# A change to a kernel

A Trainium2 kernel in raw Bass. Each change is traced through the code before it is run; then its result is given, and at the end why.

## The inputs

From the reference program:

~~~python
D_MODEL = 1024
BATCH = 1
SEQ = 512
DEPTH = 1
HEAD_DIM = 64
A_Q_HEADS = 8
A_KV_HEADS = 2
A_WINDOW = 128
B_GROUPS = ((128, 1), (512, 4), (2048, 16))
B_HEADS_PER_GROUP = 8
A_WIDTH = A_Q_HEADS * HEAD_DIM
B_WIDTH = B_HEADS_PER_GROUP * HEAD_DIM
N_BRANCHES = 2
N_BUCKETS = 32
MAX_DISTANCE = 1024
REL_HEADS = A_Q_HEADS + len(B_GROUPS) * B_HEADS_PER_GROUP
PROJ_SIZES = (A_WIDTH, A_KV_HEADS * HEAD_DIM, A_KV_HEADS * HEAD_DIM,
              len(B_GROUPS) * B_WIDTH, len(B_GROUPS) * B_WIDTH, len(B_GROUPS) * B_WIDTH,
              A_WIDTH, B_WIDTH, N_BRANCHES * D_MODEL)
IN_WIDTH = sum(PROJ_SIZES)
EPS = 1e-6
NEG_INF = -1e30
DEPTH_2 = 2
D_MIX = D_MODEL
A_HEADS = 4
A_WIDTH_2 = A_HEADS * HEAD_DIM
A_CHUNK = 128
B_HEADS = 8
B_DK = 64
B_DV = 64
B_WIDTH_2 = B_HEADS * B_DV
B_CONV = 4
B_CHUNK = 64
C_HEADS = 4
C_DK = 32
C_DV = 64
C_KEY = C_HEADS * C_DK
C_WIDTH = C_HEADS * C_DV
C_RANK = 16
C_TAU = 16.0
C_CHUNK = 64
D_FF = 2816
EPS_2 = 1e-5
def setup_inputs(seed=0):
    out = dict(first_inputs(seed))
    for name, value in second_inputs(seed + 1).items():
        if name != "x":
            out[name + "_2"] = value
    return out
def setup_inputs(seed=0):
    import zlib
    import numpy as np
    out = dict(_drawn_inputs(seed))
    spreads = {}
    factors = {'norm_gain': 8.0,
     'q_norm_a': 8.0,
     'k_norm_a': 8.0,
     'q_norm_b': 8.0,
     'k_norm_b': 8.0,
     'sink_a': 8.0,
     'b_merge': 8.0,
     'sgu_ln_g_2': 8.0,
     'sgu_ln_b_2': 58.326,
     'sgu_b_2': 3.52,
     'gdn_norm_g_2': 2.719,
     'gla_gate_up_2': 3.661,
     'gla_gate_b_2': 8.0,
     'gla_norm_g_2': 5.053}
    for name, (base, spread) in spreads.items():
        noise = np.random.default_rng([zlib.crc32(name.encode()), seed]).standard_normal(out[name].shape)
        drawn = base * np.exp(spread * noise) if base else spread * noise
        out[name] = jnp.asarray(drawn.astype(out[name].dtype))
    for name, factor in factors.items():
        out[name] = (out[name] * factor).astype(out[name].dtype)
    return out
~~~

## The kernel

This version passes the check below. Parts that the changes do not touch are left out, as marked.

~~~python
from contextlib import ExitStack
from itertools import chain
import numpy as np
import concourse.bass as bass
from concourse import mybir
F32 = mybir.dt.float32
F32R = mybir.dt.float32r
ALU = mybir.AluOpType
ACT = mybir.ActivationFunctionType
AXX = mybir.AxisListType.X
P = 128
TOK = 512
# ... lines 13 to 20 left out
CH = 64
NCH = TOK // CH
PAIRS = 4
# ... lines 24 to 70 left out
def slots():
    steps = [(6, 7), (8, 9), (10, 11)] + [(12 + 3 * i, 13 + 3 * i, 14 + 3 * i) for i in range(13)]
    share, last = {}, {0: -5, 1: -5, 2: -4, 3: -3, 4: -2, 5: -1}
    for n, tiles in enumerate(steps):
# ... lines 75 to 77 left out
        for j, w in size:
            u = 8 * n + min(7, int(8 * (at + w / 2) / total))
            share[u] = share.get(u, 0) + 1
            last[j] = u
# ... lines 82 to 84 left out
    last[TILES - 1] = UNITS + 2
    return share, last
# ... lines 87 to 111 left out
def const_columns():
# ... lines 113 to 126 left out
    put("upper64", i <= j)
# ... lines 128 to 145 left out
CONST_AT, CONSTS = const_columns()
NC = CONSTS.shape[1]
# ... lines 148 to 152 left out
PAIR_DVE = 9
SIGNALS = {
# ... lines 155 to 167 left out
    "first_params_in": "first block's parameters",
# ... lines 169 to 178 left out
    "ln_shift": "the mean of the first four tiles",
# ... lines 180 to 185 left out
    "half_hi": "ScalarE has rounded the first half of the chunk after a norm",
# ... lines 187 to 194 left out
    "conv_first": "first tap (ScalarE)",
# ... lines 196 to 206 left out
    "gla_half": "TensorE: scores, then outputs of the first two heads",
# ... lines 208 to 245 left out
    "tile_done": "the first tile of a chunk of the first block is in PSUM",
# ... lines 247 to 256 left out
    "stat_pad": "columns behind the last group's maxima and sums are set",
# ... lines 258 to 265 left out
    "merge_gate": "sigmoid of a chunk's first tile",
# ... lines 267 to 271 left out
    "pair_turned": "the first step's entries transposed in PSUM",
    "pair_dve": "VectorE's steps",
    "pair_act": "ScalarE's",
    "pair_pool": "GpSimd's",
# ... lines 276 to 278 left out
    "level_x": "X = (L masked) T in PSUM",
# ... lines 280 to 282 left out
    "level_l": "masked L",
# ... lines 284 to 294 left out
def program(nc, stream, pk, sg, consts, bias_consts, rel, p1, x_in, out):
    with ExitStack() as ctx:
# ... lines 297 to 318 left out
        const = sb("cst", 196, [P, NC])
# ... lines 320 to 324 left out
        pT = sb("pT", 136, [P, PAIRS, NCH, CH])
        LT = sb("LT", 144, [P, PAIRS, NCH, CH])
        Tm = sb("Tm", 152, [P, PAIRS, NCH, CH])
        TT = sb("TT", 160, [P, PAIRS, NCH, CH])
        tmp = sb("tmp", 168, [P, 6, TOK])
# ... lines 330 to 361 left out
        ps = nc.alloc_psum_tensor("ps", [P, 8, TOK], F32)
# ... lines 363 to 365 left out
        nwT, u_own = Tm, LT
# ... lines 367 to 401 left out
        def C(name):
            a, w = CONST_AT[name]
            return const[:, a:a + w]
        sel = C("sel").rearrange("p (a b) -> p a b", a=PAIRS)
        seln = C("seln").rearrange("p (a b) -> p a b", a=2)
        head_mean2 = C("head_mean").rearrange("p (b i) -> p b i", b=2)[:, :, 0]
        def bc(v, n=NCH):
            return v.unsqueeze(1).to_broadcast([P, n, v.shape[1]])
        def col(v):
            return v.unsqueeze(2).to_broadcast([P, v.shape[1], CH])
        def chunks(v):
            return v.rearrange("p (c t) -> p c t", t=CH)
# ... lines 414 to 437 left out
        def norm_columns(l, pe, g, tiles, bank, src):
            for t in range(tiles):
                pe.wait_ge(s["head_square"], l * NORMED + FIRST[g] + t + 1)
                for m in range(4):
                    c = 16 * g + 8 * t + 2 * m
                    mm = nc.tensor.matmul(ps[:, bank, c:c + 2], tmp[:, src + t, m * P:(m + 1) * P], head_mean2, start=True, stop=True)
            mm.then_inc(s["head_ms"], 1)
        def norm_spread(l, pe, g, t, bank):
            pe.wait_ge(s["head_rstd"], l * GROUPS + g + 1)
            for m in range(4):
                for b in range(2):
                    c = 16 * g + 8 * t + 2 * m + b
                    mm = nc.tensor.matmul(ps[64 * b:64 * b + 64, bank, m * P:(m + 1) * P], ncol[:, 1, c:c + 1].to_broadcast([P, 64]), C("ident"), start=True, stop=True)
            mm.then_inc(s["head_spread"], 1)
        def norm_rows(l, pe, g):
            pe.wait_ge(s["head_square"], l * NORMED + FIRST[g] + 4)
            for a, m in enumerate(ROW_SLOTS):
                mm = nc.tensor.matmul(ps[32 * a:32 * a + 32, 5, :], C("head_rows"), tmp[:, m, :], start=True, stop=True)
            mm.then_inc(s["head_ms"], 1)
        def row_spread(l, pe, g, a, bank):
            nc.tensor.matmul(ps[:, bank, :], sel[32 * a:32 * a + 8, 0, :], tmp[32 * a:32 * a + 8, 0, :], start=True, stop=True).then_inc(s["head_spread"], 1)
        def row_roots(l, act, g):
            act.wait_ge(s["head_ms"], l * GROUPS + g + 1)
            nc.scalar.activation(tmp[:, 0, :], ps[:, 5, :], ACT.Sqrt, scale=64.0, bias=eps_col("eps_l2")).then_inc(s["head_std"], 1)
        def row_reciprocals(l, dve, g):
            dve.wait_ge(s["head_std"], l * GROUPS + g + 1)
            nc.vector.reciprocal(tmp[:, 0, :], tmp[:, 0, :]).then_inc(s["head_rstd"], 1)
        def norm_squares(l, act, g, tiles, dst):
            if g:
                act.wait_ge(s["head_ms"], l * GROUPS + g)
            for t, tile in enumerate(tiles):
                nc.scalar.activation(tmp[:, dst + t, :], tile, ACT.Square).then_inc(s["head_square"], 1)
# ... lines 470 to 485 left out
        def between(l, pe, j, q):
# ... lines 487 to 502 left out
            if at in ((7, 2), (7, 3)):
                pe.wait_ge(*((s["gla_dve"], l * 16 + 6) if q == 2 else (s["gla_half"], l * 2 + 1)))
                for c in range(NCH):
                    for h in (0, 1) if q == 2 else (2, 3):
                        a = 256 * (h // 2) + c // 2 * CH
                        mm = te.matmul(ps[64 * (c % 2):64 * (c % 2) + 64, 6 + h % 2, a:a + CH], tmp[32 * h:32 * h + 32, 1, c * CH:(c + 1) * CH],
# ... lines 509 to 519 left out
            if at == (8, 2):
                pe.wait_ge(s["gla_dve"], l * 16 + 7)
                pe.sem_inc(s["apart_pe"], 1)
                for t in range(4):
                    mm = te.transpose(ps[:, 5, t * P:(t + 1) * P], cqk[:, 1, t * P:(t + 1) * P], C("ident"))
# ... lines 525 to 585 left out
        def in_products_act(l, act, round_chunk):
            ac = nc.scalar
            into = {IN_AU: (au, ACT.Gelu_apprx_tanh), IN_AV: (av, ACT.Gelu_apprx_tanh), IN_CR: (cr, ACT.Silu)}
            for j in range(IN_Z):
# ... lines 590 to 607 left out
                if j == IN_CR:
                    act.wait_ge(s["gla_dve"], l * 16 + 3)
                    ac.activation(tmp[:, 0, :], bcum[:, :], ACT.Exp, scale=1 / 16).then_inc(s["gla_gate_act"], 1)
                    ac.activation(tmp[:, 1, :], bcum[:, :], ACT.Exp, scale=-1 / 16).then_inc(s["gla_gate_act"], 1)
                    ac.activation(gtA[:, :], chunks(bcum[:, :])[:, :, 63], ACT.Exp, scale=1 / 16).then_inc(s["gla_gate_act"], 1)
                    act.wait_ge(s["gla_dve"], l * 16 + 4)
                    ac.activation(tmp[:, 2, :], tmp[:, 2, :], ACT.Exp, scale=1 / 16).then_inc(s["gla_gate_act"], 1)
# ... lines 615 to 637 left out
        def gates_act(l, act):
# ... lines 639 to 642 left out
            ac.activation(tmp[32:40, 3, :], rows[32:40, :], ACT.Abs, bias=params[32:40, PK_DT:PK_DT + 1]).then_inc(s["gate_act"], 1)
# ... lines 644 to 646 left out
            ac.activation(tmp[32:40, 3, :], tmp[32:40, 3, :], ACT.Exp, scale=-1.0).then_inc(s["gate_act"], 1)
# ... lines 648 to 651 left out
            ac.activation(tmp[32:40, 3, :], tmp[32:40, 3, :], ACT.Ln, bias=1.0).then_inc(s["gate_act"], 1)
            ac.activation(decay_sum[0:8, :], rows[0:8, :], ACT.Sigmoid).then_inc(s["gate_act"], 1)
        def in_products_dve(l, dve, rest_chunk):
            ve = nc.vector
            a0 = l * 16
            for j in range(IN_Z):
# ... lines 658 to 705 left out
                if c == 1:
                    dve.wait_ge(s["gla_pe"], l * 4 + 1)
                    up4 = C("upper64").unsqueeze(1).to_broadcast([P, 4, CH])
# ... lines 709 to 721 left out
        def gates_dve(l, dve):
# ... lines 723 to 729 left out
            ve.tensor_tensor_scan(bcum[:, :], C("keep"), la[:, :], 0.0, ALU.mult, ALU.add).then_inc(s["gla_dve"], 1)
            dve.wait_ge(s["gla_dve"], a0 + 3)
            ve.tensor_tensor(chunks(tmp[:, 2, :]), chunks(bcum[:, :])[:, :, 63].unsqueeze(2).to_broadcast([P, NCH, CH]), chunks(bcum[:, :]),
# ... lines 733 to 736 left out
            ve.tensor_tensor(rows[32:40, :], rows[32:40, :], tmp[32:40, 3, :], ALU.add).then_inc(s["gate_dve"], 1)
# ... lines 738 to 740 left out
            ve.tensor_tensor_scan(decay_sum[32:40, :], C("keep")[32:40, :], rows[32:40, :], 0.0, ALU.mult, ALU.add).then_inc(s["gate_dve"], 1)
        def decayed_qk(l, dve):
# ... lines 743 to 745 left out
            ve.scalar_tensor_tensor(out=cqk[:, 0, :], in0=cqk[:, 0, :], scalar=32.0 ** -0.5, in1=tmp[:, 0, :], op0=ALU.mult, op1=ALU.mult).then_inc(s["gla_dve"], 1)
            ve.tensor_tensor(tmp[:, 1, :], tmp[:, 1, :], cqk[:, 1, :], ALU.mult).then_inc(s["gla_dve"], 1)
            dve.wait_ge(s["gla_gate_act"], l * 7 + 7)
            dve.wait_ge(s["gla_dve"], a0 + 6)
            ve.tensor_tensor(cqk[:, 1, :], cqk[:, 1, :], tmp[:, 2, :], ALU.mult).then_inc(s["gla_dve"], 1)
# ... lines 751 to 787 left out
                dve.wait_ge(s["gla_dve"], a0 + 9 + c)
            ve.memset(exp_a[0:1, 1:2], 0.0).then_inc(s["gla_dve"], 1)
        TURNED = (3, 0, 0, 1)
        V_BANK = (1, 1, 2, 3)
        K_BANK = (5, 4, 6, 7)
        def mixer_pe(l, pe, chunk_q, out_early):
            te = nc.tensor
            d0 = l * PAIR_DVE * PAIRS
            def pair(pr):
                if pr:
                    pe.wait_ge(s["pair_dve"], d0 + (pr - 1) * PAIR_DVE + 5)
                else:
                    pe.wait_ge(s["head_normed"], l * NORMED + 8)
                pe.sem_inc(s["apart_pe"], 1)
                for c in range(NCH):
                    for b in (0, 64):
                        te.matmul(ps[b:b + 64, 4, c * CH:(c + 1) * CH], kT[b:b + 64, pr, c * CH:(c + 1) * CH],
                                  qT[b:b + 64, pr, c * CH:(c + 1) * CH], start=True, stop=True)
                if pr:
                    pe.wait_ge(s["pair_act"], l * 8 + pr * 2 - 1)
                    pe.wait_ge(s["pair_dve"], d0 + (pr - 1) * PAIR_DVE + 7)
                else:
                    pe.wait_ge(s["head_normed"], l * NORMED + 10)
                    pe.wait_ge(s["head_std"], l * GROUPS + 3)
                    pe.sem_inc(s["apart_pe"], 1)
                te.matmul(ps[:, 5, :], sel[32:40, pr, :], decay_sum[32:40, :], start=True, stop=True)
                te.matmul(ps[:, 6, :], sel[0:8, pr, :], decay_sum[0:8, :], start=True, stop=True)
                for c in range(NCH):
                    for b in (0, 64):
                        mm = te.matmul(ps[b:b + 64, 7, c * CH:(c + 1) * CH], kT[b:b + 64, pr, c * CH:(c + 1) * CH],
                                       kT[b:b + 64, pr, c * CH:(c + 1) * CH], start=True, stop=True)
                mm.then_inc(s["pair_ps"], 1)
            def turned(pr):
                pe.wait_ge(s["pair_dve"], d0 + pr * PAIR_DVE + 8)
                pe.sem_inc(s["apart_pe"], 1)
                for c in range(NCH):
                    for b in (0, 64):
                        mm = te.matmul(ps[b:b + 64, TURNED[pr], c * CH:(c + 1) * CH], tmp[b:b + 64, 4 + pr % 2, c * CH:(c + 1) * CH],
                                       C("eye64")[b:b + 64, :], start=True, stop=True)
                mm.then_inc(s["pair_turned"], 1)
            def by_token(src, pr, bank):
                for c in range(NCH):
                    for b in (0, 64):
                        mm = te.matmul(ps[b:b + 64, bank, c * CH:(c + 1) * CH], src[b:b + 64, pr, c * CH:(c + 1) * CH],
                                       C("eye64")[b:b + 64, :], start=True, stop=True)
                mm.then_inc(s["by_token_ps"], 1)
            def first_t_done(pr):
                pe.wait_ge(s["pair_dve"], d0 + (pr + 1) * PAIR_DVE + 3)
            def z_tile(j, t):
                if t == 0:
                    pe.wait_ge(evac[j % 2], n_evac(l, j % 2, OFF_IN) + j // 2)
                chunk_q(l, OFF_IN, j, j % 2, lambda q: between(l, pe, j, q), tiles=(t,))
            z_tile(IN_Z, 0)
            pair(0)
            z_tile(IN_Z, 1)
            pair(1)
            pe.wait_ge(evac[1], n_evac(l, 1, OFF_IN) + IN_Z // 2)
            turned(0)
            z_tile(IN_Z + 1, 0)
            pair(2)
            pe.wait_ge(evac[0], n_evac(l, 0, OFF_IN) + IN_Z // 2 + 1)
            turned(1)
            pe.wait_ge(s["conv_silu"], l * 6 + 6)
            pe.sem_inc(s["apart_pe"], 1)
            by_token(vT, 0, V_BANK[0])
            first_t_done(0)
            z_tile(IN_Z + 1, 1)
            pair(3)
            first_t_done(1)
            turned(2)
            pe.wait_ge(s["by_token_sb"], l * 8 + 1)
            pe.sem_inc(s["apart_pe"], 1)
            by_token(vT, 1, V_BANK[1])
            pe.wait_ge(evac[1], n_evac(l, 1, OFF_IN) + IN_Z // 2 + 1)
            pe.sem_inc(s["apart_pe"], 1)
            for pr in (2, 3):
                by_token(vT, pr, V_BANK[pr])
            for pr, ready in ((0, (s["pair_act"], l * 8 + 7)), (1, (s["pair_dve"], d0 + 3 * PAIR_DVE + 5)), (2, (s["pair_dve"], d0 + 3 * PAIR_DVE + 6)), (3, (s["pair_dve"], d0 + 3 * PAIR_DVE + 7))):
                pe.wait_ge(*ready)
                pe.sem_inc(s["apart_pe"], 1)
# ... lines 868 to 878 stand in the diff
                    for c in range(NCH):
                        for b in (0, 64):
                            mm = te.matmul(ps[b:b + 64, pr, c * CH:(c + 1) * CH], tmp[b:b + 64, pr, c * CH:(c + 1) * CH],
# ... lines 882 to 887 stand in the diff
                    pe.wait_ge(s["level_t"], l * LV_DVE + lev * 8 + (pr + 7 if last and pr >= 2 else 2 * pr + 6))
                    pe.sem_inc(s["apart_pe"], 1)
                    for a, (lt, rt) in enumerate(((TT, Xb), (Xb, TT))):
                        if a or not last:
                            for c in range(NCH):
                                for b in (0, 64):
# ... lines 894 to 900 stand in the diff
            pe.wait_ge(s["factored"], (l + 1) * 3 * PAIRS)
            pe.sem_inc(s["apart_pe"], 1)
            for pr in range(PAIRS):
                for c in range(NCH):
                    for b in (0, 64):
                        mm = te.matmul(ps[b:b + 64, pr, c * CH:(c + 1) * CH], bk[b:b + 64, pr, c, :], TT[b:b + 64, pr, c, :], start=True, stop=True)
                mm.then_inc(s["wu_ps"], 1)
            for pr in range(PAIRS):
                for c in range(NCH):
                    for b in (0, 64):
                        mm = te.matmul(ps[b:b + 64, 4 + pr, c * CH:(c + 1) * CH], TT[b:b + 64, pr, c, :], vN[b:b + 64, pr, c, :], start=True, stop=True)
                mm.then_inc(s["wu_ps"], 1)
            pe.wait_ge(s["w_sb"], l * 4 + 4)
            HEADS = [(pr, b) for pr in range(PAIRS) for b in (0, 64)]
            for c in range(NCH):
                st = state[:, c % 2]
                pe.wait_ge(s["rec_state"], l * 9 + c + 1)
                pe.sem_inc(s["apart_pe"], 1)
                for pr, b in HEADS:
                    mm = te.matmul(ps[b:b + 64, 0, pr * CH:(pr + 1) * CH], nwT[b:b + 64, pr, c, :], st[b:b + 64, pr, :], start=True, stop=True)
                mm.then_inc(s["rec_u"], 1)
                if c >= 2:
                    pe.wait_ge(s["rec_out_sb"], l * 8 + c - 1)
                    pe.sem_inc(s["apart_pe"], 1)
                out_at = [ps[b:b + 64, 1 + c % 2, pr * CH:(pr + 1) * CH] for pr, b in HEADS]
                for dst, (pr, b) in zip(out_at, HEADS):
                    te.matmul(dst, st[b:b + 64, pr, :], qT[b:b + 64, pr, c * CH:(c + 1) * CH], start=(pr == 0), stop=False)
                next(out_early)
                pe.wait_ge(s["rec_unew"], l * 8 + c + 1)
                pe.sem_inc(s["apart_pe"], 1)
                for pr, b in HEADS:
                    mm = te.matmul(ps[b:b + 64, 3, pr * CH:(pr + 1) * CH], kN[b:b + 64, pr, c, :], unew[b:b + 64, pr, :], start=True, stop=True)
                mm.then_inc(s["rec_increment"], 1)
                for dst, (pr, b) in zip(out_at, HEADS):
                    mm = te.matmul(dst, unew[b:b + 64, pr, :], pT[b:b + 64, pr, c, :], start=False, stop=(pr == PAIRS - 1))
                mm.then_inc(s["rec_out"], 1)
                next(out_early)
        def mixer_act(l, act, round_chunk):
            ac = nc.scalar
            d0 = l * PAIR_DVE * PAIRS
            n = c_no(l, OFF_IN)
            def pair(pr):
                late = pr > 0
                act.wait_ge(s["pair_dve"], d0 + pr * PAIR_DVE - late + 2)
                ac.activation(tmp[:, 1, :], ps[:, 5, :], ACT.Exp).then_inc(s["pair_act"], 1)
                act.wait_ge(s["pair_dve"], d0 + pr * PAIR_DVE - late + 3)
                ac.activation(tmp[:, 2, :], tmp[:, 2, :], ACT.Exp).then_inc(s["pair_act"], 1)
            def gate(j):
                p = j % 2
                act.wait_ge(s["chunk_used"], n + j + 1)
                ac.activation(zs[:, 2 * p:2 * p + 2, :], ps[:, 2 * p:2 * p + 2, :], ACT.Silu).then_inc(evac[p], 1)
            def by_token(dst, pr, m, bank):
                act.wait_ge(s["by_token_ps"], l * 8 + m + 1)
                ac.activation(dst[:, pr], chunks(ps[:, bank, :]), ACT.Copy).then_inc(s["by_token_sb"], 1)
            pair(0)
            gate(IN_Z)
            round_chunk(n + IN_Z + 2, 0)
            pair(1)
            pair(2)
            by_token(vN, 0, 0, V_BANK[0])
            gate(IN_Z + 1)
            pair(3)
            mix_hi(l, act, ((0, au[:, 0, :], "spatial_done", 1), (1, au[:, 1, :], "spatial_done", 2), (6, cr[:, 0, :], "gla_done", 1), (7, cr[:, 1, :], "gla_done", 2)))
            for pr in range(1, PAIRS):
                by_token(vN, pr, pr, V_BANK[pr])
            for pr in range(PAIRS):
                act.wait_ge(s["mixed_lo"], l * 8 + pr + 1)
                by_token(kN, pr, 4 + pr, K_BANK[pr])
            act.wait_ge(s["pair_dve"], d0 + PAIR_DVE * PAIRS)
            ac.activation(gtot[:, :, :], glast[:, :, :], ACT.Exp).then_inc(s["factor_act"], 1)
            ac.activation(egN[:, :, :], gN[:, :, :], ACT.Exp).then_inc(s["factor_act"], 1)
            act.wait_ge(s["factor_dve"], l * 2 + 1)
            ac.activation(kdN[:, :, :], kdN[:, :, :], ACT.Exp).then_inc(s["factor_act"], 1)
            round_chunk(n + IN_Z + 3, 1)
            with act.Fori(0, 5) as lev:
                for pr in range(PAIRS):
                    act.wait_ge(s["level_x"], l * 20 + lev * 4 + pr + 5)
                    act.wait_ge(s["level_tx"], l * 20 + lev * 4 + pr + 1)
                    ac.activation(Xb[:, pr, :, :], chunks(ps[:, pr, :]), ACT.Copy).then_inc(s["level_x_sb"], 1)
            for pr in range(PAIRS):
                act.wait_ge(s["wu_ps"], l * 8 + pr + 1)
                ac.activation(nwT[:, pr, :, :], chunks(ps[:, pr, :]), ACT.Copy, scale=-1.0).then_inc(s["w_sb"], 1)
            for c in range(NCH):
                act.wait_ge(s["rec_out"], l * 8 + c + 1)
                ac.activation(oT[:, :, c * CH:(c + 1) * CH], ps[:, 1 + c % 2, 0:256].rearrange("p (a t) -> p a t", t=CH), ACT.Copy).then_inc(s["rec_out_sb"], 1)
            act.wait_ge(s["rec_out_sb"], l * 8 + 8)
            act.wait_ge(s["rec_state"], l * 9 + 9)
            norm_squares(l, act, 3, [oT[:, pr, :] for pr in range(PAIRS)], 1)
            norm_roots(l, act, 3, 4, 2, 1.0, eps_col("eps2"))
            mix_hi(l, act, [(2 + pr, oT[:, pr, :], "delta_done", pr + 1) for pr in range(PAIRS)])
        def mix_hi(l, act, tiles):
            act.wait_ge(s["chunk_used"], c_no(l, OFF_OUT))
            for k, src, name, n in tiles:
                act.wait_ge(s[name], l * {"spatial_done": 2, "delta_done": 4, "gla_done": 2}[name] + n)
                nc.scalar.activation(xh[:, k, :], src, ACT.Copy).then_inc(s["mixed_hi"], 1)
        def mix_rest(l, pool, tiles, n0):
            for m, (k, src) in enumerate(tiles):
                pool.wait_ge(s["mixed_hi"], l * 8 + n0 + m + 1)
                nc.gpsimd.tensor_tensor(xl[:, k, :], src, xh[:, k, :].bitcast(F32), ALU.subtract).then_inc(s["mixed_lo"], 1)
        def mixer_pool(l, pool):
            gp = nc.gpsimd
            for j in range(IN_Z):
                rest(pool, c_no(l, OFF_IN) + j + 2, j % 2)
                if j == 2:
                    pool.wait_ge(s["spatial_params_in"], l * 16 + 16)
                    gp.tensor_tensor(sgw, sgw, C("upper128").unsqueeze(1).to_broadcast([P, 4, P]), ALU.mult).then_inc(s["spatial_pool"], 1)
                if j == 6:
                    pool.wait_ge(s["spatial_dve"], l * 16 + 13)
                    gp.tensor_tensor(av[:, :, :], av[:, :, :], sgp[:, SG_G:SG_G + 256].unsqueeze(1).to_broadcast([P, 4, 256]), ALU.mult).then_inc(s["spatial_pool"], 1)
                    pool.wait_ge(s["spatial_pool"], l * 3 + 2)
                    gp.tensor_tensor(av[:, :, :], av[:, :, :], sgp[:, SG_B:SG_B + 256].unsqueeze(1).to_broadcast([P, 4, 256]), ALU.add).then_inc(s["spatial_pool"], 1)
            for pr in range(PAIRS):
# ... lines 1013 to 1022 stand in the diff
                    pool.wait_ge(s["level_x"], l * 20 + lev * 4 + pr + 1)
                    pool.sem_inc(s["apart_pool"], 1)
                    gp.tensor_tensor(chunks(tmp[:, pr, :]), LT[:, pr], bc(const[:, lev * 64 + a0:lev * 64 + a0 + 64]), ALU.mult).then_inc(s["level_l"], 1)
# ... lines 1026 to 1033 stand in the diff
                gp.tensor_tensor(bk[:, lev], kN[:, lev], by_token(bgN, lev), ALU.mult).then_inc(s["factored"], 1)
                gp.tensor_tensor(vN[:, lev], vN[:, lev], by_token(bN, lev), ALU.mult).then_inc(s["factored"], 1)
                pool.wait_ge(s["factored"], l * 3 * PAIRS + 3 * lev + 2)
                gp.tensor_tensor(kN[:, lev], kN[:, lev], by_token(kdN, lev), ALU.mult).then_inc(s["factored"], 1)
            masks(PAIRS)
            for j in (IN_Z, IN_Z + 1):
                rest(pool, c_no(l, OFF_IN) + j + 2, j % 2)
            mix_rest(l, pool, [(2 + pr, oT[:, pr, :]) for pr in range(PAIRS)], 4)
        def mixer_dve(l, dve):
            ve = nc.vector
            d0 = l * PAIR_DVE * PAIRS
            def first_t(pr):
                dve.wait_ge(s["pair_turned"], l * 4 + pr + 1)
                ve.tensor_tensor(Tm[:, pr], bc(C("eye64")), chunks(ps[:, TURNED[pr], :]), ALU.subtract).then_inc(s["pair_dve"], 1)
            for pr in range(PAIRS):
                late = pr > 0
                e0 = d0 + pr * PAIR_DVE - late
                a1 = l * 8 + pr * 2
                R, bR, kk, qk = (chunks(ps[:, m, :]) for m in (5, 6, 7, 4))
                def done(n):
                    dve.wait_ge(s["pair_dve"], e0 + n)
                dve.wait_ge(s["pair_ps"], l * 4 + pr + 1)
                ve.tensor_tensor(chunks(tmp[:, 0, :]), R, col(gN[:, :, pr]), ALU.subtract).then_inc(s["pair_dve"], 1)
                ve.tensor_copy(glast[:, :, pr], R[:, :, 63]).then_inc(s["pair_dve"], 1)
                done(1)
                if pr:
                    dve.wait_ge(s["pair_act"], a1)
                ve.tensor_scalar(tmp[:, 2, :], tmp[:, 0, :], 0.0, None, ALU.min).then_inc(s["pair_dve"], 1)
                if pr:
                    first_t(pr - 1)
                dve.wait_ge(s["pair_act"], a1 + 1)
                ve.tensor_tensor(qT[:, pr, :], qT[:, pr, :], tmp[:, 1, :], ALU.mult).then_inc(s["pair_dve"], 1)
                dve.wait_ge(s["pair_act"], a1 + 2)
                ve.tensor_tensor(pT[:, pr], qk, chunks(tmp[:, 2, :]), ALU.mult).then_inc(s["pair_dve"], 1)
                ve.tensor_tensor(chunks(tmp[:, 3, :]), chunks(tmp[:, 2, :]), bR, ALU.mult).then_inc(s["pair_dve"], 1)
                done(6 + late)
                ve.tensor_tensor(LT[:, pr], chunks(tmp[:, 3, :]), kk, ALU.mult).then_inc(s["pair_dve"], 1)
                done(7 + late)
                if pr >= 2:
                    dve.wait_ge(s["pair_pool"], (l * PAIRS + pr) * 2 - 2)
                ve.tensor_tensor(chunks(tmp[:, 4 + pr % 2, :]), LT[:, pr], bc(C("upT1")), ALU.mult).then_inc(s["pair_dve"], 1)
                if pr == 0:
# ... lines 1076 to 1082 stand in the diff
            dve.wait_ge(s["factor_act"], l * 3 + 2)
            ve.tensor_tensor(bgN[:, :, :], bN[:, :, :], egN[:, :, :], ALU.mult).then_inc(s["factor_dve"], 1)
            def level(lev, last):
                for pr in range(PAIRS):
                    dve.wait_ge(s["level_tx"], l * 20 + lev * 4 + pr + 5)
                    for a, M in enumerate((Tm, TT)):
                        if a or not last:
                            ve.tensor_tensor(M[:, pr], M[:, pr], chunks(ps[:, 4 + 2 * (pr % 2) + a, :]), ALU.subtract).then_inc(s["level_t"], 1)
            with dve.Fori(0, 4) as lev:
                level(lev, False)
            level(4, True)
            for pr in range(PAIRS):
                dve.wait_ge(s["wu_ps"], l * 8 + 4 + pr + 1)
                ve.tensor_copy(u_own[:, pr, :, :], chunks(ps[:, 4 + pr, :])).then_inc(s["u_sb"], 1)
            dve.wait_ge(s["u_sb"], l * 4 + 4)
            for c in range(NCH):
                dve.wait_ge(s["rec_u"], l * 8 + c + 1)
                if c:
                    dve.wait_ge(s["rec_out"], l * 8 + c)
                ve.tensor_tensor(unew[:, :, :], u_own[:, :, c, :], ps[:, 0, 0:256].rearrange("p (a t) -> p a t", t=CH), ALU.add).then_inc(s["rec_unew"], 1)
                dve.wait_ge(s["rec_state"], l * 9 + c + 1)
                if c:
                    dve.wait_ge(s["rec_decayed"], l * 8 + c)
                ve.tensor_tensor(tmp[:, 0, 0:256].rearrange("p (a t) -> p a t", t=CH), state[:, c % 2], gtot[:, c, :].unsqueeze(2).to_broadcast([P, PAIRS, CH]),
                                 ALU.mult).then_inc(s["rec_decayed"], 1)
                dve.wait_ge(s["rec_decayed"], l * 8 + c + 1)
                dve.wait_ge(s["rec_increment"], l * 8 + c + 1)
                ve.tensor_tensor(state[:, (c + 1) % 2], tmp[:, 0, 0:256].rearrange("p (a t) -> p a t", t=CH), ps[:, 3, 0:256].rearrange("p (a t) -> p a t", t=CH),
                                 ALU.add).then_inc(s["rec_state"], 1)
            norm_reciprocals(l, dve, 3, 4)
            for pr in range(PAIRS):
                norm_apply(l, dve, 3, pr, oT[:, pr, :], params[:, PK_GN:PK_GN + 1], 1)
                dve.wait_ge(s["head_normed"], l * NORMED + 10 + pr + 1)
                ve.tensor_tensor(oT[:, pr, :], oT[:, pr, :], zs[:, pr, :], ALU.mult).then_inc(s["delta_done"], 1)
        def view(v, r):
            return v.rearrange("p (l r) -> p r l", r=r)
        def own(v, r):
            return v.rearrange("p (r l) -> p r l", r=r)
        def tiled(v, r):
            return view(v, r) if r == 4 else v.rearrange("p (a l) -> p a l", l=P)
        def back(v):
            return v.rearrange("p (a l) -> p a l", l=P)[:, :, ::-1]
        def gate_tile(i):
            return zg[:, i, :] if i < 6 else zg_far[:, i - 6, :]
        def unit(u):
            n, h, i = u // 8, 2 * (u // 8 % 4) + u % 2, u % 8 // 2
            return n, ORDER[n // 4], h, i
        def key_tiles(g, i):
            return [j for j in (i - 1, i, i + 1) if 0 <= j < 4] if WIDE[g] else [i]
        def norm_bank(m):
            return 2 + m % 2 if m < 2 else 2
        def probs_bank(v):
            return (6, 3)[v % 2]
        def bias_of(g, h, i):
            if not WIDE[g]:
                return (bias_near, bias_far)[g == 3][:, h, :]
            a = P if i == 0 else 0
            return bias_wide[:, h, a:a + P * len(key_tiles(g, i))]
        def rest(pool, n, p):
            pool.wait_ge(s["chunk_hi"], n + 1)
            pool.wait_ge(s["chunk_lo"], n)
            nc.gpsimd.tensor_tensor(wl[:, p, :], raw[:, p, :], wh[:, p, :].bitcast(F32), ALU.subtract).then_inc(s["chunk_lo"], 1)
        def block1_pool(pool):
            gp = nc.gpsimd
            pool.dma_start(rel_table[0:32, :], rel).then_inc(s["rel_in"], 16)
            pool.dma_start(params1[:, :], p1).then_inc(s["first_params_in"], 16)
            for k in range(KT):
                pool.wait_ge(s["h_tile_hi"], k + 1)
                gp.tensor_tensor(xl[:, k, :], h_new[:, k % 4, :], xh[:, k, :].bitcast(F32), ALU.subtract).then_inc(s["h_tile_lo"], 1)
            pool.wait_ge(s["bias_row"], 2)
            for o in range(2):
                pool.dma_start(bias_dram[2 * o:2 * o + 2].rearrange("g h r -> (g h) r"), bias_rows[0:16, o, :]).then_inc(s["bias_dram"], 16)
            pool.wait_ge(s["bias_dram"], 32)
            def toeplitz(g, dst, m):
                src = bass.AP(bias_dram_t, g * 8 * 512, [[1, P], [512, 8], [1, m]])
                return pool.dma_start(dst[:, :, 0:m], src)
            toeplitz(0, bias_wide, 384).then_inc(s["bias_wide"], 16)
            toeplitz(2, bias_near, P).then_inc(s["bias_near"], 16)
            toeplitz(3, bias_far, P).then_inc(s["bias_far"], 16)
            for n in range(2, MERGE0 + 2):
# ... lines 1163 to 1166 left out
            for pr in range(PAIRS):
                pool.wait_ge(s["y_weighted"], 4 * pr + 4)
                gp.tensor_tensor(group_out[:, 1, pr, :], group_out[:, 1, pr, :], group_out[:, 2, pr, :], ALU.add).then_inc(s["y_sum"], 1)
                pool.wait_ge(s["y_sum"], 2 * pr + 1)
                gp.tensor_tensor(group_out[:, 1, pr, :], group_out[:, 1, pr, :], group_out[:, 3, pr, :], ALU.add).then_inc(s["y_sum"], 1)
                for b in range(2):
                    k = 2 * pr + b
                    pool.wait_ge(s["y_hi"], k + 1)
                    gp.tensor_tensor(yl[:, 4 * b + pr, :], group_out[:, b, pr, :], yh[:, 4 * b + pr, :].bitcast(F32), ALU.subtract).then_inc(s["y_lo"], 1)
            for f in range(4):
                pool.wait_ge(s["merge_hi"], f + 1)
                gp.tensor_tensor(merge_l[:, 2 * f:2 * f + 2, :], merge[:, 4, :, :], merge_h[:, 2 * f:2 * f + 2, :].bitcast(F32), ALU.subtract).then_inc(s["merge_lo"], 1)
            for k in range(KT):
                pool.wait_ge(s["x1_hi"], k + 1)
                gp.tensor_tensor(xl[:, k, :], x[:, k, :], xh[:, k, :].bitcast(F32), ALU.subtract).then_inc(s["x_parts"], 1)
# ... lines 1182 to 1296 left out
        def block1_dve(dve, rest_chunk):
# ... lines 1298 to 1319 left out
            def normed(m):
                kind, a = tile_kind(QK[m])
                first = a < 4
# ... lines 1323 to 1325 left out
                if kind == "q":
                    f = cols[:, 3:4] if first else cols[:, 4:5]
                else:
                    f = params1[:, P1_QN + 1:P1_QN + 2] if first else params1[:, P1_QN + 3:P1_QN + 4]
# ... lines 1330 to 1434 left out
        def block1_pe(pe):
# ... lines 1436 to 1444 left out
            for t in range(4):
                mm = te.matmul(ps[:, 7, t * P:(t + 1) * P], rms[:, 1, t:t + 1].to_broadcast([P, P]), C("ident"), start=True, stop=True)
# ... lines 1447 to 1505 left out
            def head_mean(m):
# ... lines 1507 to 1509 left out
                te.matmul(ps[:, norm_bank(m), :], C("head_mean"), bsq[:, m % 2, :], start=True, stop=True).then_inc(s["qk_ms"], 1)
            def statistics():
# ... lines 1512 to 1516 left out
                for kind, src in enumerate((maxima, sums_of)):
                    for g in range(4):
                        for i in range(4):
                            dst = ps[32 * i:32 * i + 32, 4 + kind, g * P:(g + 1) * P]
                            if VIEW[g] == 1:
                                c = 32 * g + 8 * i
                                mm = te.matmul(dst, src[:, c:c + 32], C("flip"), start=True, stop=True)
                            else:
                                for r in range(4):
                                    c = 32 * g + 8 * r
                                    mm = te.matmul(dst.rearrange("p (l r) -> p r l", r=4)[:, r], src[:, c:c + 32], C("flip")[:, 32 * i:32 * i + 32], start=True, stop=True)
# ... lines 1528 to 1538 left out
            for q in range(SLOTS + 2):
# ... lines 1540 to 1557 left out
                if 1 <= q < SLOTS + 1:
# ... lines 1559 to 1561 left out
                    for v in two:
# ... lines 1563 to 1566 left out
                        for a in range(len(key_tiles(g, i))):
                            mm = te.transpose(ps[:, probs_bank(v), a * P:(a + 1) * P], probs[:, v % 3, a * P:(a + 1) * P], C("ident"))
# ... lines 1569 to 1641 left out
        def _(sp):
            for m in range(4):
                sp.dma_start(x[:, 2 * m:2 * m + 2, :], x_in[:, 2 * m:2 * m + 2, :]).then_inc(s[f"x_in{m}"], 16)
            sp.dma_start(const[:, :], consts).then_inc(s["consts_in"], 16)
# ... lines 1646 to 1648 left out
            with sp.Fori(1, N_CHUNKS // 2) as i:
# ... lines 1650 to 1658 left out
        def _(pool):
            gp = nc.gpsimd
            def hidden_rest(l, w, i):
                n = l * 22 + w * 11 + i + 1
                pool.wait_ge(s["hidden_hi"], n)
                gp.tensor_tensor(hl[:, bass.ds(i * 2, 2), :], hidden[:, :, :], hh[:, bass.ds(i * 2, 2), :].bitcast(F32), ALU.subtract).then_inc(s["hidden_lo"], 1)
            def down_rests(l, off):
                with pool.Fori(0, KT - 1) as f:
# ... lines 1667 to 1671 left out
            with pool.Fori(0, LAYERS) as l:
                pool.wait_ge(s["x_parts"], l * 24 + 8)
                pool.dma_start(params[:, :], pk[bass.ds(l, 1)].rearrange("a p n -> (a p) n")).then_inc(s["layer_params_in"], 16)
                with pool.Fori(0, UP // 2) as i:
# ... lines 1676 to 1682 left out
                with pool.Fori(0, UP // 2) as i:
# ... lines 1684 to 1687 left out
        def _(act):
# ... lines 1689 to 1732 left out
            def down(l, w, off):
                def evicted(k):
                    act.wait_ge(evac[1], n_evac(l, 1, off) + k + 1)
                with act.Fori(0, 5) as f:
# ... lines 1737 to 1752 left out
            with act.Fori(0, LAYERS) as l:
                act.wait_ge(s["layer_params_in"], l * 16 + 16)
                with act.Fori(0, UP // 2) as i:
# ... lines 1756 to 1777 left out
                with act.Fori(0, UP // 2) as i:
# ... lines 1779 to 1781 left out
        def _(dve):
# ... lines 1783 to 1811 left out
            def down(l, w, off):
                with dve.Fori(0, 2) as i:
# ... lines 1814 to 1836 left out
            def norm(l, w, last):
# ... lines 1838 to 1851 left out
                rest_half(last, 0)
# ... lines 1853 to 1860 left out
                dve.wait_ge(s["chunk_lo"], last)
                rest_half(last, 1)
# ... lines 1863 to 1881 left out
            with dve.Fori(0, LAYERS) as l:
                dve.wait_ge(s["chunk_lo"], c_no(l, OFF_UP1) + 2)
                dve.sem_inc(s["apart_dve"], 1)
                with dve.Fori(0, UP // 2) as i:
# ... lines 1886 to 1926 left out
                with dve.Fori(0, UP // 2) as i:
# ... lines 1928 to 1933 left out
        def _(pe):
# ... lines 1935 to 1993 left out
            def down(l, w, off):
                with pe.Fori(0, 2) as i:
# ... lines 1996 to 2011 left out
            def shift(l, w):
                pe.wait_ge(s["z_sum"], z_no(l, w) + 5)
                te.matmul(shift_ps, C("feat_mean"), zacc[:, :], start=True, stop=True).then_inc(s["ln_shift"], 1)
            def by_token(m, v, first, last):
                for t in range(4):
                    mm = te.matmul(col_ps[:, 4 * m + t:4 * m + t + 1], v[:, t * P:(t + 1) * P], C("feat_mean")[:, 0:1], start=first and m == 0 and t == 0, stop=last and m == 1 and t == 3)
# ... lines 2018 to 2023 left out
            def busy(n):
                for _ in range(n):
                    te.matmul(shift_ps[:, 0:P], C("ident"), C("feat_mean"), start=True, stop=True)
# ... lines 2027 to 2037 left out
            def norm(l, w):
# ... lines 2039 to 2045 left out
                for m, dst, name, ready in ((0, mean_ps, "ln_mean", 1), (3, rstd_ps, "ln_rstd", 4)):
                    pe.wait_ge(s["ln_column"], n * 4 + ready)
                    for t in range(4):
                        mm = te.matmul(dst[:, t * P:(t + 1) * P], lncol[:, m, t:t + 1].to_broadcast([P, P]), C("ident"), start=True, stop=True)
# ... lines 2050 to 2072 left out
            pe.sem_inc(s["level_x"], 4)
            pe.sem_inc(s["level_tx"], 4)
            block1_pe(pe)
            with pe.Fori(0, LAYERS) as l:
                first_two(l, OFF_UP1, normed(l, 0))
                with pe.Fori(1, UP // 2) as i:
# ... lines 2079 to 2139 left out
                with pe.Fori(1, UP // 2) as i:
# ... lines 2141 to 2245 left out
~~~

## The check

Each version is built for the chip and then run in the instruction-level simulator with its race detector on. The run must end, and the outputs must be finite and agree with the reference within bounds. A version can fail by a data race, a semaphore race, a deadlock, NaN or inf, wrong values, a read of memory that it has not written, or a refusal by the build. The simulator fills memory that was never written with NaN and refuses most reads of bytes that still belong to an earlier tile. The race detector takes semaphore waits and drains, with what follows from them, as order. Queue order serves between TensorE's matmuls and transposes, except in the row-tile case below; on another engine it does not order a compute instruction's write after an earlier compute instruction's read, whatever the distance. It also counts as data races, when nothing orders them, two engines on one PSUM bank and 32-partition quadrant, reads included; two matmuls from different row tiles of one tiling mode into one bank and quadrant; and two Pool instructions in which different Q7 cores both read or both write the same 16 partitions, the cores being counted from each operand's start partition. A wait on an engine's compute instruction covers its earlier compute instructions. Most reads of SBUF or PSUM bytes last written under another tensor's name are refused, padding included.

## Change 1, to the kernel above

~~~diff
--- before.py
+++ after.py
@@ -868,11 +868,13 @@
                 by_token(kT, pr, K_BANK[pr])
             pe.wait_ge(s["by_token_sb"], l * 8 + 2)
             turned(3)
-            pe.wait_ge(s["pair_dve"], d0 + PAIR_DVE * PAIRS)
+            pe.wait_ge(s["pair_dve"], d0 + PAIR_DVE * PAIRS - 1)
             pe.wait_ge(s["by_token_sb"], l * 8 + 4)
             pe.sem_inc(s["apart_pe"], 1)
-            def level(lev, last):
+            def level(lev, last, first=False):
                 for pr in range(PAIRS):
+                    if first and pr == 3:
+                        pe.wait_ge(s["pair_dve"], d0 + PAIR_DVE * PAIRS)
                     pe.wait_ge(s["level_l"], l * 20 + lev * 4 + pr + 1)
                     pe.wait_ge(s["level_t"], l * LV_DVE + lev * 8 + 2 * pr + 1)
                     pe.sem_inc(s["apart_pe"], 1)
@@ -882,6 +884,8 @@
                                            Tm[b:b + 64, pr, c, :], start=True, stop=True)
                     mm.then_inc(s["level_x"], 1)
                 for pr in range(PAIRS):
+                    if first and pr == 3:
+                        pe.wait_ge(s["pair_pool"], l * 2 * PAIRS + 7)
                     if pr < 2:
                         pe.wait_ge(s["by_token_sb"], l * 8 + 6 + 2 * pr)
                     pe.wait_ge(s["level_x_sb"], l * 20 + lev * 4 + pr + 1)
@@ -894,7 +898,8 @@
                                     mm = te.matmul(ps[b:b + 64, 4 + 2 * (pr % 2) + a, c * CH:(c + 1) * CH], lt[b:b + 64, pr, c, :],
                                                    rt[b:b + 64, pr, c, :], start=True, stop=True)
                     mm.then_inc(s["level_tx"], 1)
-            with pe.Fori(0, 4) as lev:
+            level(0, False, True)
+            with pe.Fori(1, 4) as lev:
                 level(lev, False)
             level(4, True)
             pe.wait_ge(s["level_t"], l * LV_DVE + 8 + LV_DVE)
@@ -1013,10 +1018,13 @@
                 d0 = l * PAIR_DVE * PAIRS + pr * PAIR_DVE
                 if pr == 3:
                     mix_rest(l, pool, ((0, au[:, 0, :]), (1, au[:, 1, :]), (6, cr[:, 0, :]), (7, cr[:, 1, :])), 0)
-                pool.wait_ge(s["pair_dve"], d0 + 5)
-                gp.tensor_tensor(pT[:, pr], pT[:, pr], bc(C("upper64")), ALU.mult).then_inc(s["pair_pool"], 1)
+                if pr < 3:
+                    pool.wait_ge(s["pair_dve"], d0 + 5)
+                    gp.tensor_tensor(pT[:, pr], pT[:, pr], bc(C("upper64")), ALU.mult).then_inc(s["pair_pool"], 1)
                 pool.wait_ge(s["pair_dve"], d0 + 8)
                 gp.tensor_tensor(TT[:, pr], bc(C("eye64")), chunks(tmp[:, 4 + pr % 2, :]), ALU.subtract).then_inc(s["pair_pool"], 1)
+                if pr == 3:
+                    gp.tensor_tensor(pT[:, pr], pT[:, pr], bc(C("upper64")), ALU.mult).then_inc(s["pair_pool"], 1)
             a0 = CONST_AT["upT2"][0]
             def masks(lev):
                 for pr in range(PAIRS):
@@ -1026,8 +1034,9 @@
             def by_token(v, pr):
                 return v[:, :, pr].unsqueeze(2).to_broadcast([P, NCH, CH])
             for lev in range(PAIRS):
-                masks(lev)
-                if lev == 0:
+                if lev:
+                    masks(lev)
+                else:
                     pool.wait_ge(s["by_token_sb"], l * 8 + 8)
                     pool.wait_ge(s["factor_dve"], l * 2 + 2)
                     pool.wait_ge(s["factor_act"], l * 3 + 3)
@@ -1076,7 +1085,15 @@
                     dve.wait_ge(s["head_normed"], l * NORMED + 10)
                     for a in range(2):
                         ve.tensor_tensor(cr[:, a, :], cr[:, a, :], oA[:, a, :], ALU.mult).then_inc(s["gla_done"], 1)
+            first = CONST_AT["upT2"][0]
+            def mask(pr):
+                dve.wait_ge(s["level_x"], l * 20 + pr + 1)
+                ve.tensor_tensor(chunks(tmp[:, pr, :]), LT[:, pr], bc(const[:, first:first + 64]), ALU.mult).then_inc(s["level_l"], 1)
+            mask(0)
+            mask(1)
             first_t(PAIRS - 1)
+            mask(2)
+            mask(3)
             ve.memset(state[:, 0], 0.0).then_inc(s["rec_state"], 1)
             k0 = l * 2
             ve.tensor_tensor(kdN[:, :, :], glast[:, :, :], gN[:, :, :], ALU.subtract).then_inc(s["factor_dve"], 1)
~~~

### Trace

1. Hunks in order.
   - PE: the wait on `pair_dve` before `level` drops from d0+36 to d0+35. `level` gains `first`, which waits for d0+36 at pr 3.
   - PE: in the second half of the first level, pr 3 waits for `pair_pool` l*8+7.
   - PE: level 0 is unrolled, and `pe.Fori(1, 4)` follows.
   - Pool: for pr 3, the `TT` write now comes before the `pT` mask.
   - Pool: `masks(0)` is gone; `masks(1..4)` stay.
   - DVE: four `mask(pr)` instructions write `tmp[:, 0..3, :]` from `LT` and increment `level_l`. Two stand before `first_t(3)` and two after.

2. Count of `pair_dve` (PAIR_DVE = 9). Pair 0 gives eight increments: difference 1, copy 2, min 3, qT 4, pT 5, tmp3 6, LT 7, tmp4 8. Pairs 1 to 3 give nine each, with `first_t(pr-1)` as the fourth. After pair 3 the value is d0+8+27 = d0+35, and `first_t(3)` makes it d0+36. The lowered wait therefore covers everything except `first_t(3)`. The masks do not touch this semaphore, so the count is intact.

3. Do the DVE masks overwrite tiles that are still being read? At pr 3, e0 = d0+26, and `done(7 + late)` waits for d0+34, the `LT` write. That covers the min (reads tmp 0), qT (reads tmp 1), pT and the bR product (read tmp 2), and the `LT` product (reads tmp 3). ScalarE's writes of tmp 1 and tmp 2 are covered by the waits on `pair_act` a1+1 and a1+2. The upT1 product after it touches tmp 5 only. `LT[:, 0..3]` is complete at d0+34 as well. The new operands are SBUF fp32 on VectorE, which is legal, and `first` names the same upT2 columns as Pool's `a0`. No hazard here.

4. Wait values of the masks. `pe.sem_inc(s["level_x"], 4)` gives a base of 4, and each layer adds 20. `mask(pr)` asks for l*20+1 to l*20+4, which holds at the start of every layer. The masks can therefore run before any PE work of level 0. This gives no deadlock, but these waits add no order after the PE work just before level 0.

5. `level_l` now has two incrementing engines. Could Pool's first mask of lev 1 satisfy PE's wait for DVE's mask(1)? Before `masks(1)`, Pool runs `pool.wait_ge(s["factor_dve"], l * 2 + 2)`. That increment is `bgN`, which follows mask(3) on DVE, so the four DVE increments precede all of Pool's. At a layer's end PE has waited for l*20+20 in its last level, and DVE's next-layer masks come after that through `level_tx`. The counts keep one meaning.

6. PE, first half of level 0, bank by bank. The destination is `ps[b:b + 64, pr, ...]`, so pr 0 writes bank 0, pr 1 bank 1, pr 2 bank 2 and pr 3 bank 3. Who else still uses these banks? ScalarE's reads of V_BANK (1, 1, 2, 3) end at `by_token_sb` l*8+4, which PE waits for. The remaining reader is `first_t(3)`, which reads `ps[:, TURNED[3], :]`. With `TURNED = (3, 0, 0, 1)` that is bank 1, all 128 partitions.

7. Is PE's pr 1 write to bank 1 ordered after that read?
   - PE runs `turned(3)` into bank 1 and increments `pair_turned`. It then waits for d0+35 and `by_token_sb` l*8+4, neither of which contains `first_t(3)`.
   - At pr 0 it waits for `level_l` l*20+1 (mask(0)) and writes bank 0.
   - At pr 1 it waits for `level_l` l*20+2. That is mask(1), which DVE issues before `first_t(PAIRS - 1)`.
   - The other wait is `level_t` l*LV_DVE+3. Each layer adds 4*8+4 = 36, and the wait after the levels asks for 8+LV_DVE more than l*LV_DVE, so the base is 8 and 3 is already reached. Where the base is incremented is left out, but a value this low cannot name an instruction of this layer.
   - The new guard `if first and pr == 3` stands two pairs later.

   Nothing orders the matmuls into bank 1 after DVE's read of bank 1. Before the change, d0+36 supplied that order. In time, DVE starts the read once `pair_turned` arrives while PE has only the sixteen matmuls of pr 0 to pass, so the accesses can overlap. The Trainium skill's PSUM page treats a TensorE write against a VectorE read in one bank and quadrant as a collision. Here the bytes are the same too, so `Tm[:, 3]` could also be wrong.

8. pr 2 and pr 3 of that half. mask(2) increments `level_l` to l*20+3 after `first_t(3)` in DVE order, so the order exists there. `Tm[:, 3]` is read only after d0+36. `Tm[:, 0..2]` come from first_t(0..2), all below d0+35.

9. `TT` in the second half, since Pool's masks no longer carry its order. For pr 0, PE waits for `by_token_sb` l*8+6. ScalarE reaches that only after `mixed_lo` l*8+2, which Pool increments in `mix_rest` at pr 3, after TT[0], TT[1] and TT[2]. For pr 3, `pair_pool` l*8+7 is now the `TT[3]` write: six increments from pairs 0 to 2, then TT. The late `pT[:, 3]` mask is the eighth and precedes Pool's `factored` increments, which PE awaits before the recurrence. Closed.

10. Later trips. For lev 1, Pool waits for `level_x` l*20+5+pr, which is PE's level 0 matmul of pr reading DVE's tile, so the overwrite of `tmp[:, pr]` is ordered. `pe.Fori(1, 4)` runs levels 1 to 4 only if its upper bound is inclusive. The passing form `Fori(0, 4)` plus `level(4, True)`, against ScalarE's five trips of `Fori(0, 5)`, shows that it is exclusive: levels 1, 2 and 3, then 4. The total stays 20 increments of `level_x` and `level_tx`.

11. Weighing. No cycle of waits and no unwritten read appears, and the shared `level_l` holds. The one fault is in step 7: the pr 1 matmuls of level 0 write PSUM bank 1 while `first_t(3)` may still be reading it, with no wait between them. A detector that works from waits should see it on the first layer whatever the timing. The forecast is a data race on PSUM bank 1 between TensorE and VectorE.

Verdict before the run: it fails with a data race (chance of passing: 4 in 100).

### Result

The version failed with a data race.

~~~text
PsumBankConflict: PSUM bank conflict (core 0): PE WRITE(ps) and the earlier DVE READ(ps) both use PSUM bank 1, partitions 0-31, and nothing orders them: the earlier instruction is DVE instruction #795 and engine PE is only synchronized with DVE instructions through #794.
Prior Instruction I-4628 : DVE TensorTensor wait:S[pair_turned]>=R[DVE_tmp_4583] out=[dt.float32@Tm_71_set+1536:[[2048, 128], [1, 512]]] in=[dt.float32@cst_64_set+384:[[2216, 128], [0, 8], [1, 64]], dt.float32@ps_set+512:[[4096, 128], [1, 512]]] op=AluOpType.subtract  update:S[pair_dve]++1
Current Instruction I-11592 :  PE Matmult out=[dt.float32@ps_set+512:[[4096, 64], [1, 64]]] in=[dt.float32@Tm_71_set+512:[[2048, 64], [1, 64]], dt.float32@tmp_73_set+512:[[3072, 64], [1, 64]]] start_tensor_calc=True stop_tensor_calc=True tile_size=(64, 64) tile_position=(0, 0) 
~~~

## Trying a fix

Step 7 found this. The message's PE Matmult at ps_set+512 is pr 1 of level 0 in bank 1. The DVE TensorTensor writing Tm_71_set+1536 is `first_t(3)`, instruction #795; `mask(1)`, at #794, is the last one PE knows. The d0+36 wait must stand at pr 1.

~~~diff
--- before.py
+++ after.py
@@ -874,5 +874,5 @@
             def level(lev, last, first=False):
                 for pr in range(PAIRS):
-                    if first and pr == 3:
+                    if first and pr == 1:
                         pe.wait_ge(s["pair_dve"], d0 + PAIR_DVE * PAIRS)
                     pe.wait_ge(s["level_l"], l * 20 + lev * 4 + pr + 1)
~~~

At pr 1 PE now waits for d0+36, the increment of `first_t(3)`, before it writes bank 1; pr 3's read of `Tm[:, 3]` stays covered. No count changes. No cycle arises: `first_t(3)` needs only `pair_turned` from `turned(3)`, and the two masks before it pass on earlier `level_x` counts. pr 0 still starts on the lowered wait. The remaining risk is an ordering lost with Pool's removed masks in a left-out part, which looks small. Chance of passing: 91 in 100.

The patched version passed the check.

The run confirms that the d0+36 wait at pr 1 orders the bank 1 write, and the check found no second fault; the patched version was not run on a chip. The patch cures the fault. It gives up only the overlap of pr 1's first-half products with `first_t(3)`, which was the fault, and keeps pr 0's. The products of pr 2 and pr 3 already followed `first_t(3)`, since `mask(2)` comes after it on DVE. Issuing `mask(1)` after `first_t(PAIRS - 1)` on DVE is another place to mend; it was not run.

## Why change 1 failed

The rule that decides the case comes from the PSUM page of the Trainium skill: two engines in one bank and quadrant collide, and the hardware does not arbitrate. Before the change, PE waited for d0+36 ahead of any level, so each write of a level followed the last `first_t`.

A chip would be at risk too. Here PE also overwrites the very bytes that `Tm[:, 3]` is made from.

The trace in hindsight. Step 7 decided it, and it holds: it set the DVE order of `mask(1)` and `first_t(3)` against PE's wait for `level_l` l*20+2. Recounted: 8+9+9+9 = 35 `pair_dve` increments before `first_t(3)`, 36 with it; `TT[3]` is the seventh `pair_pool` increment; `level_t` adds 4*8+4 = 36 per layer. Step 7 rested on the left-out place where the base of `level_t` is incremented, and reasoned the 8 from a printed wait. The patched version settles, for the checker, the doubts on shared `level_l`, on `TT` without Pool's masks and on the late `pT[:, 3]` mask, since it keeps all three.

To carry over. When a wait is lowered by one and the full wait is put back further down, find what the omitted instruction reads and writes, and check that the full wait, or another wait that gives the same order, stands before the waiting engine's first conflicting access. In PSUM, between two engines, that is any access to the same bank and quadrant, at whatever address. Where another semaphore from the same engine is awaited meanwhile, check whether its increment is issued before or after the omitted instruction.
